# A change to a kernel

A Trainium2 kernel in raw Bass. Each change is traced through the code before it is run; then its result is given, and at the end why.

## The inputs

From the reference program:

~~~python
D_MODEL = 1024
BATCH = 1
SEQ = 256
DEPTH = 4
CHUNK = 64
N_MIXERS = 3
HEAD_DIM = 64
N_HEADS = D_MODEL // HEAD_DIM
D_FF = -(-8 * D_MODEL // (3 * 256)) * 256
RMS_EPS = 1e-6
ROPE_THETA = 10000.0
RW_DECAY_LORA = max(32, int(round(1.8 * D_MODEL ** 0.5 / 32)) * 32)
RW_AAA_LORA = max(32, int(round(1.8 * D_MODEL ** 0.5 / 32)) * 32)
RW_MV_LORA = max(32, int(round(1.3 * D_MODEL ** 0.5 / 32)) * 32)
RW_GATE_LORA = max(32, int(round(0.6 * D_MODEL ** 0.8 / 32)) * 32)
RW_GN_EPS = HEAD_DIM * 1e-5
SB_QBLOCK = 128
DS_TOPK_MAX = 256
DS_IDX_HEADS = 8
DS_IDX_DIM = 64
DS_QBLOCK = CHUNK
DS_IN_WIDTH = 3 * D_MODEL + DS_IDX_HEADS * DS_IDX_DIM + DS_IDX_DIM + DS_IDX_HEADS
N_RWKV = (DEPTH + 2) // 3
N_SB = (DEPTH + 1) // 3
N_DSA = DEPTH // 3
DEPTH_2 = 2
H_NA = 4
H_DIL = 6
H_GQ = 6
H_GKV = 2
NA_W = H_NA * HEAD_DIM
DIL_W = H_DIL * HEAD_DIM
GQ_W = H_GQ * HEAD_DIM
GKV_W = H_GKV * HEAD_DIM
D_MIX = NA_W + DIL_W + GQ_W
GRID_W = 64
NA_KH_MAX = 8
NA_KW = 16
def setup_inputs(seed=0):
    out = dict(first_inputs(seed))
    for name, value in second_inputs(seed + 1).items():
        if name != "x":
            out[name + "_2"] = value
    return out
def setup_inputs(seed=0):
    import zlib
    import numpy as np
    out = dict(_drawn_inputs(seed))
    spreads = {}
    factors = {'norm_ffn': 2.986,
     'rw_w1': 8.0,
     'rw_w2': 8.0,
     'rw_v0': 45.346,
     'rw_v1': 17.867,
     'rw_k_k': 4.075,
     'rw_ln_w': 5.504,
     'ds_q_norm': 8.0,
     'ds_k_norm': 8.0,
     'q_norm_g_2': 4.538,
     'k_norm_g_2': 4.429,
     'out_norm_g_2': 2.856,
     'norm2_g_2': 3.694,
     'conv_b_2': 5.477,
     'rw_v2': 6.867,
     'rpb_2': 3.196}
    for name, (base, spread) in spreads.items():
        noise = np.random.default_rng([zlib.crc32(name.encode()), seed]).standard_normal(out[name].shape)
        drawn = base * np.exp(spread * noise) if base else spread * noise
        out[name] = jnp.asarray(drawn.astype(out[name].dtype))
    for name, factor in factors.items():
        out[name] = (out[name] * factor).astype(out[name].dtype)
    return out
~~~

## The kernel

This version passes the check below. Parts that the changes do not touch are left out, as marked.

~~~python
import numpy as np
import concourse.bass as bass
from concourse import mybir
from contextlib import ExitStack, contextmanager
D, S, P = 1024, 256, 128
KT = D // P
NT = S // P
NH, HD = 16, 64
F_FF = 2816
FT = F_FF // P
CH = 64
N_SEL, IDX_HEADS = 64, 8
# ... lines 13 to 18 left out
FULL = [("rwkv", 0), ("ffn", 0), ("stick", 0), ("ffn", 1), ("dsa", 0), ("ffn", 2), ("rwkv", 1), ("ffn", 3),
        ("multi", 0), ("ffn", 4), ("multi", 1), ("ffn", 5)]
PROJ = {"rwkv": 24, "stick": 24, "dsa": 30, "multi": 24}
UNITS = {"rwkv": 38, "stick": 32, "dsa": 38, "multi": 32, "ffn": 44}
TAB = {}
_at = 0
for _n, _w in [("ones", P), ("eps", 1), ("gn_eps", 1), ("ident", P), ("tri", P), ("head_ones", P), ("head_mean", P),
               ("rot0", P), ("rot1", P), ("rot2", P), ("cos0", S), ("sin0", S), ("cos1", S), ("sin1", S),
               ("cos2", S), ("sin2", S), ("stick_neg", 3 * P), ("visible", 2 * S), ("dilated", 2 * S),
# ... lines 28 to 47 left out
class Steps:
    def __init__(self, eng, sem):
        self.eng, self.sem, self.n, self.off = eng, sem, 0, 0
    def did(self, ins):
        ins.then_inc(self.sem, 1)
        self.n += 1
    def settle(self):
        self.eng.wait_ge(self.sem, self.off + self.n)
# ... lines 56 to 62 left out
def plan_layers(layers):
    out, u, dn, proj, part, vt, heads, pairs = [], 0, 0, 4, 0, 0, 0, 0
    tiles = us = 0
    for kind, idx in layers:
        out.append(dict(kind=kind, idx=idx, u=u, us=us, d=dn, proj=proj, part=part, vt=vt, heads=heads, pairs=pairs,
                        tiles=tiles, rw=sum(o["kind"] == "rwkv" for o in out),
                        mixers=sum(o["kind"] != "ffn" for o in out),
                        hs=sum(o["kind"] != "rwkv" for o in out),
                        convs=sum(o["kind"] == "ffn" and o["idx"] >= 4 for o in out),
                        multis=sum(o["kind"] == "multi" for o in out)))
# ... lines 73 to 80 left out
        if kind in ("dsa", "multi"):
            heads += NH
            tiles += 21 if kind == "dsa" else 16
        if kind in ("stick", "dsa", "multi"):
            pairs += NH // 2
    return out, u, dn
def build_program(nc, layers, x_in, wa, wd, tab_in, vec_in, na_in, out):
    f32 = mybir.dt.float32
    ALU, ACT, AX = mybir.AluOpType, mybir.ActivationFunctionType, mybir.AxisListType
# ... lines 90 to 93 left out
    with ctx:
# ... lines 95 to 97 left out
        hT = sb("hT", [P, KT, S])
        sq = sb("sq", [P, KT, S])
        qkv = sb("qkv", [P, 29, S])
        vtok = sb("vtok", [P, NT, D])
# ... lines 102 to 107 left out
        planes = sb("planes", [P, 8, KT * S])
# ... lines 109 to 112 left out
        small = sb("small", [P, 64])
# ... lines 114 to 126 left out
        def T(name):
            a, w = TAB[name]
            return tab[:, a:a + w]
        def V(name, k=None):
            a, w = VEC[name]
            return vec[:, a:a + w] if k is None else vec[:, ds(k + a, 1)] if not isinstance(k, int) \
                else vec[:, a + k:a + k + 1]
        B = [ctx.enter_context(nc.psum_tensor(f"bank{i}", [P, 512], f32)) for i in range(8)]
        sems = {}
        class _S:
            pass
# ... lines 138 to 144 stand in the diff
                  "cs_ready dec_ready rk_ready rk_sum keys_ready kt_mm kt_ready factor_ready score_mm score_ready "
                  "at_mm lt_ready padded turn_mm turned xt_ready lx_mm q_ready xn_mm xn_ready rhs_mm rhs_ready u_mm u_ready st_mm st_ready y_mm y_ready "
                  "w_hi w_lo dn_hi dn_lo h_raw h_hi act_raw act_hi xm_raw xm_hi o_raw o_hi o_ready "
                  "kk_inv kk_spread gn_inv gn_scaled gn_spread gn_affine gn_mu gn_c gn_sq gn_var gn_std gn_ready ka_ready r_k_ready v_final bonus_ready mid_ready").split():
            sems[n] = ctx.enter_context(nc.semaphore(n))
        a_loaded = [ctx.enter_context(nc.semaphore(f"a_loaded{i}")) for i in range(4)]
        d_loaded = [ctx.enter_context(nc.semaphore(f"d_loaded{i}")) for i in range(2)]
# ... lines 152 to 157 stand in the diff
            return slot((0, 5)[h // 4 % 2], h)
        def sp_(h):
            return slot(1, h)
        def ln_(h):
            return slot(2, h)
        def p_(h):
            return slot(3, h)
        def lg_(h):
            return slot(4, h)
        def four_heads(g):
            return range(4 * g, 4 * g + 4) if 0 <= g < NH // 4 else ()
        def plane(j):
            return planes[:, j, :].rearrange("p (k t) -> p k t", k=KT)
        def norm_bank(m):
            return B[2] if m and plan[m - 1]["kind"] != "ffn" else B[6]
        CC = NT
        kk_, em, kb, bb, gate, bonus = plane(0), plane(3), plane(4), plane(5), plane(6), plane(7)
        kq = planes[:, 1:3, :].rearrange("p a (k c q t) -> p (a k) c q t", k=KT // 2, c=CC, q=2)
        sc = [qkv[:, 8 * c:8 * c + 8, :].rearrange("p a b -> p (a b)").rearrange("p (i n) -> p i n", i=4)
              for c in range(CC)]
        inv = [qkv[:, 16:24, :].rearrange("p a b -> p (a b)").rearrange("p (m i n) -> p m i n", m=4, i=4),
               planes[:, 3, :].rearrange("p (m i n) -> p m i n", m=4, i=4)]
        X, XT, Q, LT = range(4)
        padded_q = [m.rearrange("p (m i n) -> p m i n", m=4, i=2)
                    for m in (hT[:, :, :].rearrange("p a b -> p (a b)"), planes[:, 0, :])]
        norms = work[:, 2:4, :].rearrange("p a b -> p (a b)")
        kq_rows = planes[:, 1:3, :].rearrange("p a (m x) -> p (a m) x", x=S)
# ... lines 185 to 193 left out
        def four(name):
            a, w = TAB[name]
            return tab[:, a:a + w].unsqueeze(1).broadcast_to([P, 4, P])
        def rwkv_pe(pe, L, product, project, transpose_v, out_proj):
# ... lines 198 to 218 left out
            for n in range(KT):
                p, c = n % 2, slice(n * P, (n + 1) * P)
# ... lines 221 to 232 left out
            def gather(n, b, which):
                q = 32 * (n % 4)
                return mm(b[q:q + 32, n // 4 * S:(n // 4 + 1) * S], T(which), sq[:, n, :], start=True, stop=True)
            def spread(n, src):
                q = 32 * (n % 4)
                a = TAB["head_back"][0]
                return mm(B[n % 4][:, 0:S], tab[q:q + 32, a:a + P], src[q:q + 32, n // 4 * S:(n // 4 + 1) * S],
# ... lines 240 to 244 left out
            for n in range(KT):
# ... lines 246 to 248 left out
                mm(B[4 + n % 3][:, 0:S], T("head_ones"), hT[:, n, :], start=True, stop=True)\
# ... lines 250 to 261 left out
            for g in range(4):
                if g >= 2:
                    pe.wait_ge(s["kt_ready"], 4 * r + g - 1)
                src = kb if g < 2 else bb
                for i in range(4):
                    last = nc.tensor.transpose(B[2 + g % 2][:, i * P:(i + 1) * P], src[:, 4 * (g % 2) + i, 0:P],
                                               T("ident"))
# ... lines 269 to 271 left out
            def first_step(g):
                G = 4 * r + g
                pe.wait_ge(s["padded"], G + 1)
                for c in range(CC):
                    for t in range(2):
                        last = mm(B[c][:, t * S:(t + 1) * S], bb[:, 2 * g + t, c * P:(c + 1) * P],
                                  padded_q[g % 2][:, 2 * t + c, :, 0:P], start=True, stop=True)
                    last.then_inc(s["at_mm"], 1)
            def level_product(g, lv):
                G = 4 * r + g
                for c in range(CC):
# ... lines 283 to 288 left out
                    for i in range(4):
                        last = mm(B[c][:, i * P:(i + 1) * P], inv[c][:, LT, i, :],
                                  inv[c][:, X, i, :] if lv else T("ident"), start=True, stop=True)
                    last.then_inc(s["lx_mm"], 1)
                    if lv > 1:
                        for i in range(4):
                            last = nc.tensor.transpose(B[2 + c][:, i * P:(i + 1) * P], inv[c][:, X, i, :], T("ident"))
# ... lines 296 to 311 left out
            def scores(g, c, t):
                k = 4 * (4 * r + g) + 2 * c + t
                if c or t:
                    pe.wait_ge(s["score_ready"], k)
                q, cs = padded_q[g % 2][:, 2 * t + c, :, :], slice(c * P, (c + 1) * P)
                mm(B[6][:, :], kb[:, 2 * g + t, cs], q, start=True, stop=True)
                mm(B[7][:, 0:S], bb[:, 2 * g + t, cs], q[:, :, P:2 * P], start=True, stop=True)\
                    .then_inc(s["score_mm"], 1)
            def right(g, c):
# ... lines 321 to 327 left out
                for i, h, n, po in heads_of(g):
                    b = B[4 + i % 2][:, c * P + (i // 2) * HD:c * P + (i // 2 + 1) * HD]
                    last = mm(b, sc[c][:, i, 0:P], vtok[:, c, h * HD:(h + 1) * HD], start=True, stop=(c == 0))
                    if c:
                        o = (i // 2) * HD
                        last = mm(b, kq[po:po + HD, n, 1, 0, :], work[po:po + HD, 4, o:o + HD],
                                  start=False, stop=True)
                last.then_inc(s["rhs_mm"], 1)
            def solve(g, c):
# ... lines 337 to 340 left out
                for i, h, n, po in heads_of(g):
                    o = (i % 2) * P + (i // 2) * HD
                    last = mm(B[6][:, c * S + i * HD:c * S + (i + 1) * HD], sc[c][:, i, 3 * P:4 * P],
                              work[:, c, o:o + HD], start=True, stop=True)
                last.then_inc(s["u_mm"], 1)
            def state(g):
                G = 4 * r + g
                pe.wait_ge(s["u_ready"], 2 * G + 1)
                for i, h, n, po in heads_of(g):
                    b = B[7][po:po + HD, (i // 2) * HD:(i // 2 + 1) * HD]
                    mm(b, sqf[:, n * P + po:n * P + po + HD], vtok[:, 0, h * HD:(h + 1) * HD],
                       start=True, stop=False)
                    last = mm(b, sqf[:, D + n * P + po:D + n * P + po + HD],
                              work[:, 2, i * HD:(i + 1) * HD], start=False, stop=True)
                last.then_inc(s["st_mm"], 1)
            def outputs(g, c):
                G = 4 * r + g
                pe.wait_ge(s["u_ready"], 2 * G + c + 1)
                for i, h, n, po in heads_of(g):
                    b = B[4 + i % 2][po:po + HD, S + (i // 2) * P:S + (i // 2 + 1) * P]
                    mm(b, vtok[:, c, h * HD:(h + 1) * HD], sc[c][:, i, P:2 * P], start=True, stop=False)
                    last = mm(b, work[:, 2 + c, i * HD:(i + 1) * HD], sc[c][:, i, 2 * P:3 * P],
                              start=False, stop=(c == 0))
                    if c:
                        last = mm(b, work[po:po + HD, 4, (i // 2) * HD:(i // 2 + 1) * HD],
                                  kq[po:po + HD, n, 1, 1, :], start=False, stop=True)
                last.then_inc(s["y_mm"], 1)
            for g in range(5):
# ... lines 369 to 372 left out
                if g:
                    scores(g - 1, 0, 0)
                for lv in range(7):
                    if g < 4:
                        level_product(g, lv)
                    if g:
                        if lv in (0, 1, 2):
                            scores(g - 1, (lv + 1) // 2, (lv + 1) % 2)
# ... lines 381 to 395 left out
            for n in range(KT + 2):
                if n < KT:
                    if n >= 2:
                        pe.wait_ge(s["gn_c"], 8 * r + n - 1)
                    mm(B[n % 2][:, 0:S], T("head_mean"), oT[:, n, :], start=True, stop=True)\
# ... lines 401 to 411 left out
        def rwkv_act(act, L, A, evac, xm_hi, tokens_v, out_split):
# ... lines 413 to 425 left out
            for n in range(KT):
# ... lines 427 to 434 left out
                A(sq[:, n, :], qkv[:, 8 + n, :], ACT.Square, scale=V(f"k_k_{j}", n)).then_inc(s["kk_sq"], 1)
# ... lines 436 to 440 left out
            for n in range(KT):
                for c in range(CC):
                    cs = slice(c * P, (c + 1) * P)
                    A(dec[:, n, c, 1:P + 1], oT[:, n, cs], ACT.Exp, scale=-KAPPA,
                      bias=small[:, 2 * n + c:2 * n + c + 1])
                    last = A(em[:, n, cs], oT[:, n, cs], ACT.Exp, scale=KAPPA,
                             bias=small[:, 16 + 2 * n + c:17 + 2 * n + c])
# ... lines 448 to 475 left out
            def copy_y(g, c):
                act.wait_ge(s["y_mm"], 8 * r + 2 * g + c + 1)
                for p in range(2):
                    po = HD * p
# ... lines 480 to 513 left out
            A(norms, B[7][:, :], ACT.Sqrt, bias=T("gn_eps")).then_inc(s["gn_std"], 1)
            out_split(L, 30, rw_o_split, lambda n: act.wait_ge(s["gn_ready"], 8 * r + n + 1))
        def rwkv_dve(dve, L, v, step, lo, out_split, add_out):
# ... lines 517 to 522 left out
            def mixed(group, i, j):
# ... lines 524 to 528 left out
                v.scalar_tensor_tensor(out=work[:, j, :], in0=sq[:, k, :] if num else sq[:, ds(k, 1), :],
                                       scalar=vec[:, a + k:a + k + 1] if num else vec[:, ds(k + a, 1)],
                                       in1=hT[:, k, :] if num else hT[:, ds(k, 1), :],
                                       op0=ALU.mult, op1=ALU.add).then_inc(s["xm_raw"], 1)
# ... lines 533 to 568 left out
            v.tensor_scalar(small[:, 16:32].unsqueeze(2), mids, -KAPPA, None, ALU.mult).then_inc(s["mid_ready"], 1)
# ... lines 570 to 572 left out
            v.reciprocal(norms, norms).then_inc(s["kk_inv"], 1)
# ... lines 574 to 578 left out
            for n in range(KT):
# ... lines 580 to 586 left out
                v.tensor_tensor(bb[:, n, :], bb[:, n, :], em[:, n, :], ALU.mult).then_inc(s["keys_ready"], 1)
# ... lines 588 to 591 left out
            def first_masks(g):
                for c in range(CC):
# ... lines 594 to 600 left out
                    v.tensor_tensor(lt, lt, four("ident"), ALU.add).then_inc(s["lt_ready"], 1)
# ... lines 602 to 607 left out
            def score_masks(g, c, t):
# ... lines 609 to 615 left out
                v.tensor_tensor(sc[c][:, two_heads, 2 * P:3 * P], B[7][:, 0:S].rearrange("p (i n) -> p i n", i=2),
                                tab[:, a + P:a + 2 * P].unsqueeze(1).broadcast_to([P, 2, P]), ALU.mult)\
# ... lines 618 to 633 left out
            v.reciprocal(norms, norms).then_inc(s["gn_inv"], 1)
            for n in range(KT):
# ... lines 636 to 638 left out
                v.tensor_scalar(oT[:, n, :], oT[:, n, :], V(f"ln_w_{j}", n), V(f"ln_b_{j}", n), ALU.mult, ALU.add)\
# ... lines 640 to 642 left out
        def rwkv_pool(pool, L, pstep):
            r = L["rw"]
            g_, j = nc.gpsimd, L["idx"]
            for n in range(KT):
                Vt = qkv[:, 16 + n, :]
# ... lines 648 to 650 left out
                g_.tensor_scalar(work[:, n % 2, :], bb[:, n, :], 1.0, V(f"k_a_{j}", n), ALU.subtract, ALU.mult)\
# ... lines 652 to 654 left out
                else:
# ... lines 656 to 658 left out
                    pstep.did(g_.tensor_tensor(mix, v_first[:, n, :], Vt, ALU.subtract))
                    pstep.settle()
                    pstep.did(g_.tensor_tensor(mix, mix, bonus[:, n, :], ALU.mult))
                    pstep.settle()
                    g_.tensor_tensor(Vt, Vt, mix, ALU.add).then_inc(s["v_final"], 1)
                    pool.wait_ge(s["v_final"], 8 * r + n + 1)
            for n in range(KT):
                pool.wait_ge(s["dec_ready"], 8 * r + n + 1)
                g_.tensor_tensor(kq[:, n, :, 1, :], chunks(qkv[:, n, :]), dec[:, n, :, 1:P + 1], ALU.mult)
                g_.tensor_tensor(kb[:, n, :], qkv[:, 8 + n, :], em[:, n, :], ALU.mult).then_inc(s["r_k_ready"], 1)
# ... lines 669 to 671 left out
            for g in range(4):
                G, q = 4 * r + g, padded_q[g % 2]
                if g < 2:
                    if g:
                        pool.wait_ge(s["xt_ready"], 2 * G)
                    pstep.did(g_.memset(q[0:HD, :, 1, :], 0.0))
                    pstep.settle()
                    pstep.did(g_.memset(q[HD:P, :, 0, :], 0.0))
                    pstep.settle()
# ... lines 681 to 683 left out
                pstep.did(g_.tensor_copy(q[0:HD, :, 0, :], kq_rows[0:HD, 4 * g:4 * g + 4, :]))
                pstep.settle()
# ... lines 686 to 691 left out
            for n in range(KT):
                pool.wait_ge(s["gn_affine"], 8 * r + n + 1)
                pstep.did(g_.tensor_tensor(oT[:, n, :], oT[:, n, :], bonus[:, n, :], ALU.add))
                pstep.settle()
# ... lines 696 to 742 left out
        def _(pe):
            mm = nc.tensor.matmul
            pe.wait_ge(s["const_loaded"], 16 * N_CONST)
            def norm(m):
                for k in range(KT):
                    pe.wait_ge(s["sq_ready"], 8 * m + k + 1)
                    last = mm(norm_bank(m)[:, 0:S], T("ones"), sq[:, k, :], start=(k == 0), stop=(k == KT - 1))
                last.then_inc(s["ssum_ready"], 1)
            def product(dst, w, x, ready=None):
                for k in range(KT):
                    if ready:
                        pe.wait_ge(s[ready[0]], ready[1] + k + 1)
                    ks = slice(k * P, (k + 1) * P)
# ... lines 756 to 762 left out
            def ffn(L):
                f, d = L["d"] // FT, L["d"]
                def gate_up(i, q, first=False):
                    for g in range(2):
                        unit(L, 2 * q + g, i, B[4 + q][:, g * S:(g + 1) * S], h_split,
                             ready=("h_ready", 8 * L["hs"]) if first and g == 0 else None)
                def down(i, q, first=False, final=False):
                    pe.wait_ge(s["act_ready"], i * 2 + (FT * f + q + 1))
                    pe.wait_ge(s["dn_lo"], i * 2 + (d + q + 1))
                    for m in range(KT):
                        o, ms = B[m // 2][:, (m % 2) * S:(m % 2 + 1) * S], slice(m * P, (m + 1) * P)
# ... lines 774 to 789 left out
            def project(L, first, count, x):
# ... lines 791 to 794 left out
                peeled = x is h_split and first == 0 and L["kind"] != "rwkv"
                if peeled:
                    four_units(0, ("h_ready", 8 * L["hs"]))
# ... lines 798 to 802 left out
            def transpose_v(L, dst_done=True):
                for g in range(4):
                    if g >= 2:
                        pe.wait_ge(s["vtok_ready"], L["vt"] + g - 1)
                    for i in range(4):
                        last = nc.tensor.transpose(B[g % 2][:, i * P:(i + 1) * P],
                                                   qkv[:, 16 + 4 * (g % 2) + i, (g // 2) * P:(g // 2 + 1) * P],
                                                   T("ident"))
# ... lines 811 to 818 left out
            def stick(L):
# ... lines 820 to 823 left out
                def z(h):
                    po, t = HD * (h % 2), h // 2
                    if h >= 2:
                        pe.wait_ge(s["zm_ready"], h - 1)
                    mm(B[h % 2][:, 0:S], qkv[po:po + HD, 8 + t, 0:P], qkv[po:po + HD, t, :], start=True, stop=True)
                    mm(B[h % 2][:, S:S + P], qkv[po:po + HD, 8 + t, P:S], qkv[po:po + HD, t, P:S],
                       start=True, stop=True).then_inc(s["z_done"], 1)
                def suffix(h):
# ... lines 832 to 835 left out
                    mm(b[:, 0:S], T("tri"), sp_(h)[:, 0:S], start=True, stop=False, skip_group_check=True)
                    mm(b[:, P:S], T("ones"), sp_(h)[:, S:384], start=False, stop=True, skip_group_check=True)
                    mm(b[:, S:384], T("tri"), sp_(h)[:, S:384], start=True, stop=True,
                       skip_group_check=True).then_inc(s["cum_done"], 1)
                def pv(h):
                    po, t = HD * (h % 2), h // 2
# ... lines 842 to 845 left out
                    mm(b[po:po + HD, 0:S], vtok[:, 0, h * HD:(h + 1) * HD], p_(h)[:, 0:S], start=True, stop=False,
                       skip_group_check=True)
                    mm(b[po:po + HD, P:S], vtok[:, 1, h * HD:(h + 1) * HD], p_(h)[:, S:384], start=False, stop=True,
                       skip_group_check=True).then_inc(s["pv_done"], 1)
                for g in range(NH // 4 + 1):
# ... lines 851 to 857 left out
            def norm_rope_mm(L, n, row, gained, rot):
                g = L["tiles"] + n
                if gained:
                    pe.wait_ge(s["nr_in"], L["heads"] + n + 1)
                else:
                    pe.wait_ge(s["proj_evac"], L["proj"] + 21)
                if n >= 2:
                    pe.wait_ge(s["qk_ready"], g - 1)
                b = B[2 + n % 2]
                if gained:
                    mm(b[:, 0:S], T("head_mean"), work[:, n % 2, :], start=True, stop=True)
                last = mm(b[:, S:2 * S], T(rot), work[:, 2 + n % 2, :] if gained else qkv[:, row, :],
                          start=True, stop=True)
# ... lines 871 to 884 stand in the diff
                        pe.wait_ge(s["pt_ready"], H + h - 1)
                    p_ = planes[:, 0, (h % 4) * 512:(h % 4 + 1) * 512]
                    for st in range(NT):
                        for qt in range(NT):
                            last = nc.tensor.transpose(B[2 + h % 2][:, st * S + qt * P:st * S + (qt + 1) * P],
                                                       p_[:, qt * S + st * P:qt * S + (st + 1) * P], T("ident"))
                    last.then_inc(s["t_done"], 1)
                def pv(h):
                    po, t = HD * (h % 2), h // 2
                    pe.wait_ge(s["pt_ready"], H + h + 1)
                    if h % 2 == 0 and t >= 2:
                        pe.wait_ge(s["ot_evac"], O + t - 1)
                    for st in range(NT):
                        last = mm(B[4 + t % 2][po:po + HD, 0:S], vtok[:, st, h * HD:(h + 1) * HD],
                                  planes[:, 2, (h % 2) * 512 + st * S:(h % 2) * 512 + (st + 1) * S],
# ... lines 900 to 910 stand in the diff
                        pv(t - 3)
            def out_sum(L, seg):
                a, b = SEGMENTS[seg]
                pe.wait_ge(s["on_sq"], 8 * L["multis"] + b)
                if seg >= 2:
                    pe.wait_ge(s["on_std"], 3 * L["multis"] + seg - 1)
                for n in range(a, b):
                    last = mm(B[6 + seg % 2][:, S:2 * S], T("ones"), sq[:, n, :], start=(n == a), stop=(n == b - 1))
                last.then_inc(s["on_sum"], 1)
            def dsa(L):
# ... lines 921 to 925 left out
                for qt in range(NT):
                    o, qs = B[5][:, qt * 8:(qt + 1) * 8], slice(qt * P, (qt + 1) * P)
# ... lines 928 to 938 left out
                pe.wait_ge(s["qk_ready"], L["tiles"] + 21)
                for i in range(IDX_HEADS):
                    po, t = HD * (i % 2), 24 + i // 2
                    if i >= 2:
                        pe.wait_ge(s["idx_relu"], i - 1)
                    for qt in range(NT):
                        last = mm(B[i % 2][:, qt * S:(qt + 1) * S], qkv[po:po + HD, t, qt * P:(qt + 1) * P],
                                  qkv[po:po + HD, 28, :], start=True, stop=True)
# ... lines 947 to 951 left out
                softmax_heads(L)
                out_proj(L, 30, x_split[2])
            ROT = [None, None, "rot1", "rot1", "rot1", "rot2", "rot2", "rot2"]
            def multi(L):
                project(L, 0, 16, h_split)
                for j in range(8):
                    project_one(L, 16 + j)
                    for n in (2 * j, 2 * j + 1):
                        g = L["tiles"] + n
                        pe.wait_ge(s["nr_in"], L["heads"] + n + 1)
                        if n >= 2:
                            pe.wait_ge(s["qk_ready"], g - 1)
                        b = B[2 + n % 2]
                        last = mm(b[:, 0:S], T("head_mean"), work[:, n % 2, :], start=True, stop=True)
                        if ROT[n % 8]:
                            last = mm(b[:, S:2 * S], T(ROT[n % 8]), work[:, 2 + n % 2, :], start=True, stop=True)
                        last.then_inc(s["nr_mm"], 1)
                pe.wait_ge(s["proj_evac"], L["proj"] + 24)
                pe.wait_ge(s["qk_ready"], L["tiles"] + 16)
                transpose_v(L)
                pe.wait_ge(s["vtok_ready"], L["vt"] + 4)
                softmax_heads(L)
                out_sum(L, 2)
                out_proj(L, 24, x_split[2])
            for L in plan:
# ... lines 977 to 979 left out
                dict(ffn=ffn, stick=stick, dsa=dsa, multi=multi, rwkv=lambda L: rwkv_pe(pe, L, product, project, transpose_v, out_proj))[L["kind"]](L)
        @block.scalar
        def _(act):
# ... lines 983 to 991 left out
            def root_table():
                A(small[:, 63:64], T("eps"), ACT.Sqrt)
            def norm(L):
# ... lines 995 to 1006 left out
                A(small_std, norm_bank(m)[:, 0:S], ACT.Sqrt, bias=T("eps"), scale=1.0 / D).then_inc(s["std_ready"], 1)
# ... lines 1008 to 1010 left out
                if L["kind"] != "rwkv":
                    for k in range(KT):
                        act.wait_ge(s["h_raw"], 8 * m + k + 1)
                        A(h_split[:, 0, k, :], hT[:, k, :], ACT.Copy).then_inc(s["h_hi"], 1)
# ... lines 1015 to 1039 left out
            def evac(L, first, count, mixed=None):
                u, p = L["u"] + first, first
                def four_units(i):
                    for j in range(4):
                        hi(L, first + j + AHEAD, i)
                        if mixed is not None:
                            xm_hi(L, mixed, i, j)
                        act.wait_ge(s["a_used"], i * 4 + (u + j + 1))
                        A(qkv[:, ds(i * 4 + (first + j), 1), :], B[4 + j][:, 0:S], ACT.Copy)\
# ... lines 1049 to 1077 left out
            def evac_one(L, n, row):
                act.wait_ge(s["a_used"], L["u"] + n + 1)
                A(qkv[:, row, :], B[4 + n % 4][:, 0:S], ACT.Copy).then_inc(s["proj_evac"], 1)
            def stick(L):
# ... lines 1082 to 1086 left out
                O = L["pairs"]
# ... lines 1088 to 1090 left out
                def exp_abs(h):
# ... lines 1092 to 1094 left out
                    step.did(A(e_(h), zm_(h), ACT.Abs))
                    step.settle()
                    A(e_(h), e_(h), ACT.Exp, scale=-1.0).then_inc(s["e_done"], 1)
                def log(h):
                    act.wait_ge(s["e_done"], h + 1)
                    if h >= 4:
                        act.wait_ge(s["sp_ready"], h - 3)
                    A(ln_(h), e_(h), ACT.Ln, bias=1.0).then_inc(s["ln_ready"], 1)
                def weights(h):
# ... lines 1104 to 1106 left out
                    A(p_(h), lg_(h), ACT.Exp).then_inc(s["p_ready"], 1)
                for g in range(NH // 4 + 2):
# ... lines 1109 to 1124 left out
            def norm_rope_in(L, n, row, gain):
                g = L["tiles"] + n
                if gain is None:
# ... lines 1128 to 1130 left out
                if n >= 2:
                    act.wait_ge(s["qk_ready"], g - 1)
                A(work[:, n % 2, :], qkv[:, row, :], ACT.Square)
                A(work[:, 2 + n % 2, :], qkv[:, row, :], ACT.Copy, scale=V(gain, row)).then_inc(s["nr_in"], 1)
            def norm_rope_std(L, n):
                act.wait_ge(s["nr_mm"], L["tiles"] + n + 1)
                A(work[:, 4 + n % 2, :], B[2 + n % 2][:, 0:S], ACT.Sqrt, bias=T("eps")).then_inc(s["nr_std"], 1)
            def softmax_heads(L):
                H, O = L["heads"], L["pairs"]
# ... lines 1140 to 1148 stand in the diff
                    act.wait_ge(s["t_done"], H + h + 1)
                    if h >= 2:
                        act.wait_ge(s["pv_done"], 2 * O + h - 1)
                    A(planes[:, 2, (h % 2) * 512:(h % 2 + 1) * 512], B[2 + h % 2][:, :], ACT.Copy)\
                        .then_inc(s["pt_ready"], 1)
                def pair(t):
                    if L["kind"] == "dsa":
                        o_pair(L, t)
                    else:
                        act.wait_ge(s["pv_done"], 2 * O + 2 * t + 2)
                        A(sq[:, t, :], B[4 + t % 2][:, 0:S], ACT.Square).then_inc(s["on_sq"], 1)
                        A(oT[:, t, :], B[4 + t % 2][:, 0:S], ACT.Copy).then_inc(s["ot_evac"], 1)
                for t in range(NH + 4):
                    if t < NH:
                        exps(t)
                    if 0 <= t - 2 < NH:
                        copy_turned(t - 2)
                    if L["kind"] == "multi" and t == NH + 1:
                        out_root(L, 0)
                        out_root(L, 1)
                    if t >= 4 and (t - 4) % 2 == 1:
                        pair((t - 4) // 2)
            def dsa(L):
# ... lines 1172 to 1179 left out
                A(small[:, 16:32], B[5][:, 0:16], ACT.Copy,
                  scale=IDX_HEADS ** -0.5 * HD ** -0.5).then_inc(s["proj_evac"], 1)
                for j in range(8):
                    if 22 + j + AHEAD < 30:
                        hi(L, 22 + j + AHEAD)
                    tiles = range(3 * j, min(3 * j + 3, 21))
                    for n in tiles:
# ... lines 1187 to 1191 left out
                    if not len(tiles) > 1:
                        evac_one(L, 22 + j, 16 + j)
                for i in range(IDX_HEADS):
# ... lines 1195 to 1197 left out
                    A(planes[:, 1, (i % 2) * 512:(i % 2 + 1) * 512], B[i % 2][:, :], ACT.Relu)\
                        .then_inc(s["idx_relu"], 1)
                tokens_v(L)
                softmax_heads(L)
                out_weights(L, 30)
            def multi(L):
# ... lines 1204 to 1214 left out
                softmax_heads(L)
# ... lines 1216 to 1229 left out
            def out_root(L, seg):
                a, b = SEGMENTS[seg]
                act.wait_ge(s["on_sum"], 3 * L["multis"] + seg + 1)
                A(work[:, seg, :], B[6 + seg % 2][:, S:2 * S], ACT.Sqrt, bias=T("eps"),
                  scale=1.0 / ((b - a) * P)).then_inc(s["on_std"], 1)
            for L in plan:
# ... lines 1236 to 1238 left out
                dict(ffn=ffn, stick=stick, dsa=dsa, multi=multi,
                     rwkv=lambda L: rwkv_act(act, L, A, evac, xm_hi, tokens_v, out_split))[L["kind"]](L)
        @block.vector
        def _(dve):
            v = nc.vector
            step = Steps(dve, s["dve_step"])
            dve.wait_ge(s["const_loaded"], 16 * N_CONST)
            dve.wait_ge(s["x_loaded"], 16)
            v.memset(small[:, 48:49], 0.0).then_inc(s["x_added"], 8)
            v.memset(small[:, 41:42], 0.0).then_inc(s["proj_evac"], 4)
# ... lines 1249 to 1269 left out
            def norm(L, gain):
# ... lines 1271 to 1273 left out
                step.did(v.reciprocal(r, work[:, 7, :]))
                step.settle()
# ... lines 1276 to 1278 left out
                for k in range(KT + 2):
                    if k < KT:
                        v.scalar_tensor_tensor(out=hT[:, k, :], in0=xT[:, k, :], scalar=V(gain, k), in1=r,
                                               op0=ALU.mult, op1=ALU.mult).then_inc(s["h_raw"], 1)
                    if k >= 2 and L["kind"] != "rwkv":
                        n = k - 2
                        dve.wait_ge(s["h_hi"], 8 * L["hs"] + n + 1)
                        v.tensor_tensor(h_split[:, 1, n, :], hT[:, n, :], h_split[:, 0, n, :].bitcast(f32),
                                        ALU.subtract).then_inc(s["h_ready"], 1)
            def ffn(L):
# ... lines 1289 to 1291 left out
                def tile_pair(i, final):
                    for q in range(2):
# ... lines 1294 to 1299 left out
                        if conv:
# ... lines 1301 to 1304 left out
                            step.did(v.tensor_scalar(c, g[:, 0:S], w[1], w[3], ALU.mult, ALU.add))
                            step.settle()
                            step.did(v.scalar_tensor_tensor(out=c[:, 1:S], in0=g[:, 0:S - 1], scalar=w[0],
                                                            in1=c[:, 1:S], op0=ALU.mult, op1=ALU.add))
                            step.settle()
                            v.scalar_tensor_tensor(out=c[:, 0:S - 1], in0=g[:, 1:S], scalar=w[2],
                                                   in1=c[:, 0:S - 1], op0=ALU.mult, op1=ALU.add)\
# ... lines 1312 to 1325 left out
                for b in range(4):
                    x2 = xT[:, 2 * b:2 * b + 2, :].rearrange("p a b -> p (a b)")
                    v.tensor_tensor(x2, x2, B[b][:, :], ALU.add).then_inc(s["x_added"], 2)
            def add_out(L, first, skipped=0):
                for n in range(KT):
# ... lines 1331 to 1333 left out
                    v.tensor_tensor(xT[:, n, :], xT[:, n, :], B[4 + n % 4][:, 0:S], ALU.add)\
# ... lines 1335 to 1340 left out
            def stick(L):
                lo_loop(L, 20)
                lo(L, 23)
                def masked(h):
                    dve.wait_ge(s["z_done"], h + 1)
                    v.scalar_tensor_tensor(out=zm_(h), in0=B[h % 2][:, 0:384], scalar=HD ** -0.5,
                                           in1=T("stick_neg"), op0=ALU.mult, op1=ALU.add).then_inc(s["zm_ready"], 1)
                def softplus(h):
# ... lines 1349 to 1351 left out
                    v.scalar_tensor_tensor(out=sp_(h), in0=zm_(h),
                                           scalar=0.0, in1=ln_(h), op0=ALU.max, op1=ALU.add)\
# ... lines 1354 to 1360 left out
                for g in range(NH // 4 + 2):
# ... lines 1362 to 1372 left out
            def norm_rope(L, n, row, gained, rope):
                g = L["tiles"] + n
                b, r, t1 = B[2 + n % 2], work[:, 4 + n % 2, :], work[:, 6, :]
                x = work[:, 2 + n % 2, :] if gained else qkv[:, row, :]
                dst = qkv[:, row, :]
                dve.wait_ge(s["nr_mm"], g + 1)
                if gained:
                    dve.wait_ge(s["nr_std"], L["heads"] + n + 1)
                    step.did(v.reciprocal(r, r))
                if rope:
                    step.did(v.tensor_tensor(t1, b[:, S:2 * S], T("sin" + rope), ALU.mult))
                    t2 = work[:, 7, :]
                    step.did(v.tensor_tensor(t2, x, T("cos" + rope), ALU.mult))
                    step.settle()
                    if gained:
                        step.did(v.tensor_tensor(t2, t2, t1, ALU.add))
                        step.settle()
                        v.tensor_tensor(dst, t2, r, ALU.mult).then_inc(s["qk_ready"], 1)
                    else:
                        v.tensor_tensor(dst, t2, t1, ALU.add).then_inc(s["qk_ready"], 1)
                else:
                    step.settle()
                    v.tensor_tensor(dst, x, r, ALU.mult).then_inc(s["qk_ready"], 1)
# ... lines 1396 to 1415 stand in the diff
                    step.did(v.reciprocal(r, small[:, 4 + 2 * (h % 2):6 + 2 * (h % 2)]))
                    step.settle()
                    for qt in range(NT):
                        p_ = planes[:, 0, (h % 4) * 512 + qt * S:(h % 4) * 512 + (qt + 1) * S]
# ... lines 1420 to 1427 stand in the diff
                        o_low(L, (t - 7) // 2)
            def dsa(L):
                lo_loop(L, 20)
                for j in range(7):
                    if 23 + j < 30:
                        lo(L, 23 + j)
                    for n in range(3 * j, 3 * j + 3):
                        norm_rope(L, n, n if n < 16 else n + 8, n < 16, "0")
                sc = planes[:, 4, 0:512]
                for i in range(IDX_HEADS):
# ... lines 1438 to 1440 left out
                    for qt in range(NT):
                        cols = slice(qt * S, (qt + 1) * S)
                        last = v.scalar_tensor_tensor(
                            out=sc[:, cols], in0=planes[:, 1, (i % 2) * 512 + qt * S:(i % 2) * 512 + (qt + 1) * S],
                            scalar=small[:, 16 + 8 * qt + i:17 + 8 * qt + i],
                            in1=(T("visible") if i == 0 else sc)[:, cols], op0=ALU.mult, op1=ALU.add)
                    last.then_inc(s["idx_added"], 1)
                dve.wait_ge(s["idx_added"], IDX_HEADS)
                for _ in range(N_SEL // 8):
                    for qt in range(NT):
                        step.did(v.max(top8[:, 8 * qt:8 * qt + 8], sc[:, qt * S:(qt + 1) * S]))
                    step.settle()
                    for qt in range(NT):
                        row = sc[:, qt * S:(qt + 1) * S]
                        step.did(v.match_replace(row, top8[:, 8 * qt:8 * qt + 8], row, TAKEN))
# ... lines 1456 to 1467 stand in the diff
                lo_loop(L, 16)
                for j in range(8):
                    if 19 + j < 24:
                        lo(L, 19 + j)
# ... lines 1472 to 1481 stand in the diff
                    step.did(v.reciprocal(work[:, 3 + seg, :], work[:, seg, :]))
                    for n in range(*SEGMENTS[seg]):
                        dve.wait_ge(s["ot_evac"], L["pairs"] + n + 1)
                        step.settle()
                        v.scalar_tensor_tensor(out=oT[:, n, :], in0=oT[:, n, :], scalar=V(f"out_g{L['idx']}", n),
                                               in1=work[:, 3 + seg, :], op0=ALU.mult, op1=ALU.mult)\
                            .then_inc(s["on_ready"], 1)
                last = SEGMENTS[-1][0]
# ... lines 1490 to 1499 left out
            for L in plan:
# ... lines 1501 to 1503 left out
                dict(ffn=ffn, stick=stick, dsa=dsa, multi=multi,
                     rwkv=lambda L: rwkv_dve(dve, L, v, step, lo, out_split, add_out))[L["kind"]](L)
        @block.gpsimd
        def _(pool):
            pstep = Steps(pool, s["pool_step"])
            pool.wait_ge(s["tab_loaded"], 16)
            pool.wait_ge(s["const_loaded"], 16 * N_CONST)
            for L in plan:
                if L["kind"] == "rwkv":
                    rwkv_pool(pool, L, pstep)
# ... lines 1514 to 1519 stand in the diff
    t = np.zeros((P, TAB_W), np.float32)
    def put(name, a):
        o, w = TAB[name]
        t[:, o:o + w] = a
    i = np.arange(P)
    put("ident", np.eye(P))
    put("ones", 1.0)
    put("tri", i[:, None] >= i[None, :])
# ... lines 1528 to 1564 left out
    qq = (np.arange(NT)[None, :, None] * P + i[:, None, None])
# ... lines 1566 to 1570 left out
    put("dilated", np.where(count > 0, np.log(np.maximum(count, 1)), NEG).reshape(P, -1))
# ... lines 1572 to 1576 left out
    for lv in range(7):
# ... lines 1578 to 1581 left out
        if lv == 0:
            put("level0t", np.eye(P) - blk.T)
    return t
def cols(vv):
    return np.asarray(vv).reshape(-1, P).T
# ... lines 1587 to 1592 left out
def layout(layers, I):
    A, Dn = [], []
    for kind, idx in layers:
# ... lines 1596 to 1603 left out
        elif kind == "dsa":
# ... lines 1605 to 1608 left out
        elif kind == "multi":
# ... lines 1610 to 1662 left out
    na = b.reshape(2, 4, NT, P, S).transpose(0, 3, 1, 2, 4).reshape(2, P, 4 * NT * S)
    x = I["x"][0].T.reshape(KT, P, S).transpose(1, 0, 2)
    c_ = np.ascontiguousarray
    return dict(x=c_(x), wa=c_(wa), wd=c_(wd), tab=constants(), vec=vec, na=c_(na.astype(np.float32)))
def kernel(**inputs):
# ... lines 1668 to 1677 left out
    return np.ascontiguousarray(y.transpose(1, 0, 2).reshape(D, S).T)[None]
~~~

## The check

Each version is built for the chip and then run in the instruction-level simulator with its race detector on. The run must end, and the outputs must be finite and agree with the reference within bounds. A version can fail by a data race, a semaphore race, a deadlock, NaN or inf, wrong values, a read of memory that it has not written, or a refusal by the build. The simulator fills memory that was never written with NaN and refuses most reads of bytes that still belong to an earlier tile.

## Change 1, to the kernel above

~~~diff
--- before.py
+++ after.py
@@ -138,7 +138,7 @@
         for n in ("const_loaded tab_loaded x_loaded x_added sq_ready ssum_ready std_ready h_ready a_used d_used silu_ready "
                   "act_ready conv_ready dve_step pool_step act_step proj_evac vtok_done vtok_ready stored "
                   "z_done zm_ready ln_ready sp_ready cum_done lg_ready p_ready pv_done ot_evac "
-                  "e_done s_done sm_ready nmx_ready e_ready pn_ready t_done pt_ready "
+                  "e_done k_padded s_done sm_ready nmx_ready e_ready pn_ready t_done pt_ready "
                   "nr_in nr_mm nr_std qk_ready idx_mm idx_relu idx_added wi_mm wi_ready sel_ready na_loaded "
                   "on_sq on_sum on_std on_ready "
                   "xx_ready xm_ready lora1_mm lora1_ready lora2_mm lora2_ready kk_sq kk_sum kk_std kk_done "
@@ -152,6 +152,11 @@
         s = sems
         N_CONST = 2
         block = ctx.enter_context(nc.Block())
+        def padded_k(L, t):
+            m = hT[:, :, :].rearrange("p a b -> p (a b)") if t < 4 else planes[:, 5 if L["kind"] == "dsa" else 4, :]
+            return m.rearrange("p (m i n) -> p m i n", m=4, i=2)[:, t % 4, :, :]
+        def score_banks(t):
+            return (B[0], B[1]) if t % 2 == 0 else (B[6], B[7])
         def slot(p, h):
             return planes[:, p, (h % 4) * 512:(h % 4) * 512 + 384]
         def zm_(h):
@@ -871,14 +876,14 @@
                 last.then_inc(s["nr_mm"], 1)
             def softmax_heads(L):
                 H, O = L["heads"], L["pairs"]
-                def scores(h):
-                    po, t = HD * (h % 2), h // 2
-                    if h >= 2:
-                        pe.wait_ge(s["sm_ready"], H + h - 1)
+                def scores(t):
+                    pe.wait_ge(s["k_padded"], H // 2 + t + 1)
+                    if t >= 2:
+                        pe.wait_ge(s["sm_ready"], H + 2 * t - 2)
                     for qt in range(NT):
-                        last = mm(B[h % 2][:, qt * S:(qt + 1) * S], qkv[po:po + HD, t, qt * P:(qt + 1) * P],
-                                  qkv[po:po + HD, 8 + t, :], start=True, stop=True)
-                    last.then_inc(s["s_done"], 1)
+                        last = mm(score_banks(t)[qt][:, :], qkv[:, t, qt * P:(qt + 1) * P], padded_k(L, t),
+                                  start=True, stop=True)
+                    last.then_inc(s["s_done"], 2)
                 def turn(h):
                     pe.wait_ge(s["pn_ready"], H + h + 1)
                     if h >= 2:
@@ -900,11 +905,12 @@
                                   start=(st == 0), stop=(st == NT - 1))
                     last.then_inc(s["pv_done"], 1)
                 for t in range(NH + 3):
-                    if t < NH:
-                        scores(t)
+                    if t < NH and t % 2 == 0:
+                        scores(t // 2)
                     if 0 <= t - 2 < NH:
                         turn(t - 2)
                     if L["kind"] == "multi" and t == NH:
+                        pe.wait_ge(s["sm_ready"], H + NH)
                         out_sum(L, 0)
                         out_sum(L, 1)
                     if 0 <= t - 3 < NH:
@@ -1140,9 +1146,9 @@
                 def exps(h):
                     act.wait_ge(s["nmx_ready"], H + h + 1)
                     for qt in range(NT):
+                        k = 4 * (h // 2 % 2) + 2 * qt + h % 2
                         last = A(planes[:, 0, (h % 4) * 512 + qt * S:(h % 4) * 512 + (qt + 1) * S],
-                                 planes[:, 1, (h % 2) * 512 + qt * S:(h % 2) * 512 + (qt + 1) * S], ACT.Exp,
-                                 bias=small[:, 2 * (h % 2) + qt:2 * (h % 2) + qt + 1],
+                                 planes[:, 1, k * S:(k + 1) * S], ACT.Exp, bias=small[:, 48 + k:49 + k],
                                  accum_out=small[:, 4 + 2 * (h % 2) + qt:5 + 2 * (h % 2) + qt])
                     last.then_inc(s["e_ready"], 1)
                 def copy_turned(h):
@@ -1396,20 +1402,25 @@
                 dve.wait_ge(s["qk_ready"], g + 1)
             def softmax_heads(L, bias):
                 H = L["heads"]
-                def shifted(h):
-                    dve.wait_ge(s["s_done"], H + h + 1)
-                    sm = planes[:, 1, (h % 2) * 512:(h % 2 + 1) * 512]
-                    if h >= 2:
-                        dve.wait_ge(s["e_ready"], H + h - 1)
-                    bb = bias(h)
-                    if bb is None:
-                        v.tensor_scalar(sm, B[h % 2][:, :], HD ** -0.5, None, ALU.mult).then_inc(s["sm_ready"], 1)
-                    else:
-                        v.scalar_tensor_tensor(out=sm, in0=B[h % 2][:, :], scalar=HD ** -0.5, in1=bb,
-                                               op0=ALU.mult, op1=ALU.add).then_inc(s["sm_ready"], 1)
-                    dve.wait_ge(s["sm_ready"], H + h + 1)
-                    v.tensor_reduce(small[:, 2 * (h % 2):2 * (h % 2) + 2], sm.rearrange("p (a b) -> p a b", a=NT),
-                                    AX.X, ALU.max, negate=True).then_inc(s["nmx_ready"], 1)
+                def shifted(t):
+                    dve.wait_ge(s["s_done"], H + 2 * t + 2)
+                    if t >= 2:
+                        dve.wait_ge(s["e_ready"], H + 2 * t - 2)
+                    k = 4 * (t % 2)
+                    for qt in range(NT):
+                        sm = planes[:, 1, (k + 2 * qt) * S:(k + 2 * qt + 2) * S].rearrange("p (a b) -> p a b", a=2)
+                        src = score_banks(t)[qt][:, :].rearrange("p (a b) -> p a b", a=2)
+                        bb = bias(t, qt)
+                        if bb is None:
+                            last = v.tensor_scalar(sm, src, HD ** -0.5, None, ALU.mult)
+                        else:
+                            last = v.scalar_tensor_tensor(out=sm, in0=src, scalar=HD ** -0.5, in1=bb,
+                                                          op0=ALU.mult, op1=ALU.add)
+                    last.then_inc(s["sm_ready"], 2)
+                    dve.wait_ge(s["sm_ready"], H + 2 * t + 2)
+                    v.tensor_reduce(small[:, 48 + k:52 + k],
+                                    planes[:, 1, k * S:(k + 4) * S].rearrange("p (a b) -> p a b", a=4),
+                                    AX.X, ALU.max, negate=True).then_inc(s["nmx_ready"], 2)
                 def normed(h):
                     dve.wait_ge(s["e_ready"], H + h + 1)
                     r = small[:, 8 + 2 * (h % 2):10 + 2 * (h % 2)]
@@ -1420,8 +1431,8 @@
                         last = v.tensor_scalar(p_, p_, r[:, qt:qt + 1], None, ALU.mult)
                     last.then_inc(s["pn_ready"], 1)
                 for t in range(NH + 1):
-                    if t < NH:
-                        shifted(t)
+                    if t < NH and t % 2 == 0:
+                        shifted(t // 2)
                     if 0 <= t - 1 < NH:
                         normed(t - 1)
                     if L["kind"] == "dsa" and t >= 7 and t % 2:
@@ -1456,12 +1467,14 @@
                     step.settle()
                 step.did(v.tensor_scalar(sc, sc, TAKEN / 2, NEG, ALU.is_gt, ALU.mult))
                 step.settle()
-                softmax_heads(L, lambda h: sc)
+                softmax_heads(L, lambda t, qt: both(sc, qt))
                 for n in range(AHEAD):
                     lo(L, 30 + n)
                 for n in range(5, KT):
                     o_low(L, n)
                 add_out(L, 30)
+            def both(m, qt):
+                return m[:, qt * S:(qt + 1) * S].unsqueeze(1).broadcast_to([P, 2, S])
             top8 = planes[:, 4, 512:528]
             def multi(L):
                 r = L["multis"]
@@ -1472,10 +1485,10 @@
                     for n in (2 * j, 2 * j + 1):
                         norm_rope(L, n, n, True, (None, None, "1", "1", "1", "2", "2", "2")[n % 8])
                 dve.wait_ge(s["na_loaded"], 16 * (r + 1))
-                def bias(h):
-                    if h < 4:
-                        return planes[:, 5, h * 512:(h + 1) * 512]
-                    return T("dilated") if h < 10 else None
+                def bias(t, qt):
+                    if t < 2:
+                        return planes[:, 5, :].rearrange("p (h q n) -> p h q n", h=4, q=NT)[:, 2 * t:2 * t + 2, qt, :]
+                    return both(T("dilated"), qt) if t < 5 else None
                 softmax_heads(L, bias)
                 def normed_segment(seg):
                     dve.wait_ge(s["on_std"], 3 * r + seg + 1)
@@ -1514,6 +1527,22 @@
                 if L["kind"] == "multi":
                     pool.wait_ge(s["h_ready"], 8 * (L["hs"] + 1))
                     pool.dma_start(planes[:, 5, :], na_in[L["idx"], :, :]).then_inc(s["na_loaded"], 16)
+                if L["kind"] in ("dsa", "multi"):
+                    pool.wait_ge(s["h_ready"], 8 * (L["hs"] + 1))
+                    for t in range(0, KT, 4):
+                        for i in range(2):
+                            other = slice(HD * (1 - i), HD * (1 - i) + HD)
+                            for n in range(t, t + 4):
+                                last = nc.gpsimd.memset(padded_k(L, n)[other, i, :], 0.0)
+                            pstep.did(last)
+                            pstep.settle()
+                    for n in range(KT):
+                        pool.wait_ge(s["qk_ready"], L["tiles"] + KT + n + 1)
+                        pstep.did(nc.gpsimd.tensor_copy(padded_k(L, n)[0:HD, 0, :], qkv[0:HD, 8 + n, :]))
+                        pstep.settle()
+                        nc.gpsimd.tensor_copy(padded_k(L, n)[HD:P, 1, :], qkv[HD:P, 8 + n, :])\
+                            .then_inc(s["k_padded"], 1)
+                        pool.wait_ge(s["k_padded"], L["heads"] // 2 + n + 1)
 SEGMENTS = [(0, 2), (2, 5), (5, 8)]
 MIXER_GAIN = {("rwkv", 0): 0, ("stick", 0): 1, ("dsa", 0): 2, ("rwkv", 1): 3, ("multi", 0): 4, ("multi", 1): 5}
 def constants():
~~~

### Trace

1. The diff, hunk by hunk.
   - Semaphore list: adds `k_padded`.
   - Helpers: `padded_k` views `hT` for t<4, and plane 5 (dsa) or plane 4 (multi) for t≥4. `score_banks` gives B0/B1 for even pairs and B6/B7 for odd pairs.
   - PE `softmax_heads`: scores become per pair, 128 rows by 512 columns, with `s_done` +2.
   - PE loop: scores run at even t, and a `sm_ready` wait stands before `out_sum`.
   - ACT `exps`: reads plane 1 slot k and bias `small[:, 48+k]`. `accum_out` is unchanged.
   - DVE `shifted`: per pair, writes plane 1 slots and `small[:, 48:56]`, with `sm_ready` and `nmx_ready` +2. `normed` is unchanged.
   - DVE loop: `shifted` runs at even t only.
   - dsa and multi: bias functions take (t, qt).
   - Pool: memsets and copies into `padded_k`, with `k_padded` +1 per pair.

2. Shapes and contents of `padded_k`. `hT` flattens to 8·256 = 2048 = 4·2·256, so each t%4 gives [128, 2, 256]. For i=0, `other` is 64:128, so half 0 is zero there and receives K rows 0:64. For i=1 the halves swap. The product over 128 rows then gives head 2t in columns 0:256 and head 2t+1 in columns 256:512: 512 fp32 values, one bank. Both operands start at partition 0. The memsets and copies are GpSimd work on SBUF only, which is legal.

3. Is every byte of `padded_k` written before the PE reads it? The memsets are settled before the copies. Copy n waits `qk_ready` at tiles+8+n+1, the K tile of row 8+n. The second copy follows the settle of the first and raises `k_padded`. `scores(t)` waits `H // 2 + t + 1`; with 16 heads per layer and 8 increments per layer, the counts agree: 1 to 8 in dsa, 9 to 16 in the first multi. This closes.

4. Does the memset of `hT` overtake its readers? Pool waits `h_ready` at 8(hs+1). DVE raises that with the subtract that reads `hT`, after `h_hi` from ACT's read. The dsa index product (lines 928 to 938) is left out, so whether it reads `hT` is not visible. Other uses of planes 4 and 5 in the unseen splits are equally unseen. Nothing printed fails here.

5. PSUM banks. `scores(0)` takes B0/B1, `scores(1)` B6/B7, and `scores(2)` returns to B0/B1 after `sm_ready` reaches H+2, the evacuation of pair 0. `scores(7)` waits H+12, covering pair 5. `pv` uses B4/B5 and `turn` B2/B3. In multi, `out_sum` writes B6 and B7 after the new wait `sm_ready` ≥ H+16, so DVE's reads there are over. Projections earlier used B6/B7, and multi waits for all 24 in `proj_evac`. The collision described in the Trainium skill's PSUM page does not arise here.

6. Slots of plane 1. Pair t takes k0 = 4(t%2), and slot k0+2qt+a holds query tile qt of head a. `exps` reads 4(h//2%2)+2qt+h%2, the same slot. The reduce over [128, 4, 256] fills `small[:, 48+k0:52+k0]` in that order. `shifted(2)` overwrites slots 0 to 3 after `e_ready` ≥ H+2, when heads 0 and 1 are done; `shifted(7)` waits H+12, heads 0 to 11. The maxima share that cover.

7. Deadlock? PE t=2: `scores(1)`, then `turn(0)` after `pn_ready` 1. DVE t=0: `shifted(0)`; t=1: `normed(0)`; t=2: `shifted(1)`, `normed(1)`. ACT: `exps(0)`, `exps(1)`, `exps(2)`, `copy_turned(0)`, `exps(3)`, `copy_turned(1)`. Each wait is supplied by an earlier step elsewhere. The last pair, `shifted(7)` at DVE t=14, needs `e_ready` H+12, supplied by `exps(11)`. No cycle appears.

8. The sums, `small[:, 4:8]`, keep their two-deep rotation: `accum_out=small[:, 4 + 2 * (h % 2) + qt:...]`. They are read by `v.reciprocal(r, small[:, 4 + 2 * (h % 2):6 + 2 * (h % 2)])` in `normed(h)`. What holds `exps(h+2)` until `normed(h)` has read? In the old loop DVE ran `shifted(h+2)` at step h+2, after `normed(h)` at step h+1 with its settle, so the old `nmx_ready` H+h+3 implied the read.

9. The new order for even h: `exps(2)` waits `nmx_ready` H+3, met when `shifted(1)` raises it to H+4. `shifted(1)` follows `normed(0)` on DVE, so head 0's sums are safe.

10. The new order for odd h: `exps(3)` waits `nmx_ready` H+4, met by the same `shifted(1)` at DVE step 2. `normed(1)` stands after `shifted(1)` in that step: `if t < NH and t % 2 == 0: shifted(t // 2)`, then `normed(t - 1)`. So the signal precedes the reciprocal that reads `small[:, 6:8]`, which `exps(3)` writes.

11. Could another wait on ACT close it? Before `exps(3)`, ACT passes `copy_turned(0)`, which waits `t_done` H+1. That follows `turn(0)` on `pn_ready` H+1, i.e. `normed(0)` only. `copy_turned(1)`, which would imply `normed(1)`, comes after `exps(3)` in ACT step t=3. `exps` has only the one wait, printed whole. The `e_ready` wait in `normed(1)` is H+2, from `exps(1)`, and does not bound `exps(3)`.

12. A middle and a last trip: `exps(9)` against `normed(7)`: `nmx_ready` H+10 comes from `shifted(4)`, before `normed(7)` in DVE step 8; ACT has then passed `copy_turned(6)`, implying `normed(6)` only. `exps(15)` against `normed(13)` is the same. DVE and ACT are independent processors ordered only by semaphores, per the Trainium skill's big-picture page, so this write after a read is unordered.

13. Weighing. Padding, banks, slots and counts close on printed lines, save the unseen `hT` and plane users. The unordered pair on `small[:, 6:8]` exists in the first dsa layer on every schedule, whether or not timing spoils a value; a race detector should report it before any comparison of outputs. The forecast is a data race between ACT's accumulator write and DVE's reciprocal.

Verdict before the run: it fails with a data race (chance of passing: 5 in 100).

### Result

The version failed with a data race.

~~~text
RaceCondition: Single-core race (core 0)
WRITE(small) without proper synchronization with prior op READ(small) which is DVE instruction #934, but this WRITE is only synchronized with DVE instructions through #933.
Prior Instruction I-16659 : DVE Reciprocal wait:S[e_ready]>=2 out=[dt.float32@small_set+10:[[64, 128], [1, 2]]] in=[dt.float32@small_set+6:[[64, 128], [1, 2]]]  update:S[dve_step]++1
Current Instruction I-12428 : ACT Activation wait:S[nmx_ready]>=4 out=[dt.float32@planes_set+1536:[[16384, 128], [1, 256]], dt.float32@small_set+6:[[64, 128], [1, 1]]] in=[dt.float32@planes_set+3328:[[16384, 128], [1, 256]], dt.float32@small_set+53:[[64, 128], [1, 1]], 1, 0] func=ActivationFunctionType.Exp 
~~~

## Trying a fix

Steps 8 to 12 found this fault. The message's READ is `normed(1)` taking columns 6 and 7 after `e_ready` 2; its WRITE is `exps(3)`, held only by `nmx_ready` 4. The sums need a rotation of four heads, and the change has just freed columns 0 to 3.

~~~diff
--- before.py
+++ after.py
@@ -1150,5 +1150,5 @@
                         last = A(planes[:, 0, (h % 4) * 512 + qt * S:(h % 4) * 512 + (qt + 1) * S],
                                  planes[:, 1, k * S:(k + 1) * S], ACT.Exp, bias=small[:, 48 + k:49 + k],
-                                 accum_out=small[:, 4 + 2 * (h % 2) + qt:5 + 2 * (h % 2) + qt])
+                                 accum_out=small[:, 2 * (h % 4) + qt:2 * (h % 4) + qt + 1])
                     last.then_inc(s["e_ready"], 1)
                 def copy_turned(h):
@@ -1425,5 +1425,5 @@
                     dve.wait_ge(s["e_ready"], H + h + 1)
                     r = small[:, 8 + 2 * (h % 2):10 + 2 * (h % 2)]
-                    step.did(v.reciprocal(r, small[:, 4 + 2 * (h % 2):6 + 2 * (h % 2)]))
+                    step.did(v.reciprocal(r, small[:, 2 * (h % 4):2 * (h % 4) + 2]))
                     step.settle()
                     for qt in range(NT):
~~~

Sums of head h now fill `small[:, 0:8]` by `h % 4`, clear of `r` in columns 8 to 11. `exps(5)` waits for `shifted(2)`, which follows `normed(1)` and its settle; later trips repeat this. Columns 0 to 3 held the old maxima over the same stretch. No wait or count changes. The main risk is a hidden second fault, most likely in multi, where plane 4 is newly used and its other users lie in left-out lines. Chance of passing: 77 in 100.

The patched version passed the check.

The run confirms that the race on the sums is gone and that no second fault shows in the simulator; the patched version was not run on a chip. The patch cures the fault, adds no wait and gives up only the free columns 0 to 3. "The sums need a rotation of four heads" is too strong: three would do, since `shifted((h + 3) // 2)` follows `normed(h)` for odd and even h.

## Why change 1 failed

The rule is that a reused column which another engine reads may be written only after the writer is synchronized with the completion of its last read. It comes from the code and the message. Before the change, `shifted(h+2)` stood after `normed(h)` on DVE, so its signal implied the read. A chip could be harmed: the Trainium skill's big-picture page says engines run in parallel and calls unsynchronized access a real hazard.

The trace in hindsight. The forecast before the run was right. Steps 10 and 11 decided it, and both hold.

Step 4 rested on left-out lines for readers of `hT` and planes 4 and 5. The patched version differs from the failing one only in the two lines that place the sums, so the simulator raises nothing there; the chip was not run.

To carry over. When per-item signals are merged into one per pair, list every buffer that the old per-item signal protected by its place in the producer's order, including small accumulator columns, and check that the new signal, or another wait, still places each old read before the write that reuses the same bytes. A deeper rotation can restore that order, as it does here.
